# A change to a kernel

A Trainium2 kernel in raw Bass. Each change is traced through the code before it is run; then its result is given, and at the end why.

## The inputs

From the reference program:

~~~python
D_MODEL = 1024
BATCH = 1
SEQ = 512
DEPTH = 2
MEM_LEN = 256
ROPE_THETA = 10000.0
EPS = 1e-6
Q_BLOCK = 128
MAX_POS_OFFSET = 4096
DIFF_HEADS = 8
DIFF_HEAD_DIM = 64
DIFF_V_DIM = 2 * DIFF_HEAD_DIM
DIFF_QK_W = DIFF_HEADS * 2 * DIFF_HEAD_DIM
DIFF_V_W = DIFF_HEADS * DIFF_V_DIM
MLA_HEADS = 8
MLA_Q_LORA = 384
MLA_KV_LORA = 256
MLA_NOPE_DIM = 64
MLA_ROPE_DIM = 32
MLA_V_DIM = 64
MLA_QK_DIM = MLA_NOPE_DIM + MLA_ROPE_DIM
MLA_V_W = MLA_HEADS * MLA_V_DIM
CROSS_HEADS = 4
CROSS_HEAD_DIM = 128
CROSS_W = CROSS_HEADS * CROSS_HEAD_DIM
N_BRANCHES = 3
D_FF = 4 * D_MODEL
IN_SIZES = (DIFF_QK_W, DIFF_QK_W, DIFF_V_W, MLA_Q_LORA, MLA_KV_LORA + MLA_ROPE_DIM, CROSS_W, N_BRANCHES * D_MODEL)
IN_WIDTH = sum(IN_SIZES)
D_MIX = D_MODEL
W_GROUP = D_MIX // 4
HEAD_DIM = 64
ROT_DIM = HEAD_DIM // 4
ROPE_THETA_2 = 500000.0
DSA_HEADS = W_GROUP // HEAD_DIM
IDX_HEADS = 8
IDX_DIM = 32
IDX_ROT = IDX_DIM // 4
DSA_TOPK = 256
NSA_HEADS = W_GROUP // HEAD_DIM
CMP_LEN = 32
def setup_inputs(seed=0):
    out = dict(first_inputs(seed))
    for name, value in second_inputs(seed + 1).items():
        if name != "x":
            out[name + "_2"] = value
    return out
def setup_inputs(seed=0):
    import zlib
    import numpy as np
    out = dict(_drawn_inputs(seed))
    spreads = {}
    factors = {'g_mix': 4.753,
     'b_gate': 8.0,
     'diff_q_gain': 8.0,
     'diff_k_gain': 7.863,
     'diff_lambda': 3.702,
     'diff_out_gain': 7.744,
     'mla_qa_gain': 8.0,
     'mla_kva_gain': 8.0,
     'mla_q_gain': 8.0,
     'mla_k_gain': 8.0,
     'mem_gain': 8.0,
     'cross_q_gain': 8.0,
     'cross_k_gain': 8.0,
     'g_mlp': 2.876,
     'pe_cmp_2': 64.0,
     'norm_w_2': 4.89,
     'w_cmp_k_2': 8.0,
     'w_cmp_v_2': 3.893,
     'pool_scale_2': 8.0}
    for name, (base, spread) in spreads.items():
        noise = np.random.default_rng([zlib.crc32(name.encode()), seed]).standard_normal(out[name].shape)
        drawn = base * np.exp(spread * noise) if base else spread * noise
        out[name] = __import__('jax').numpy.asarray(drawn.astype(out[name].dtype))
    for name, factor in factors.items():
        out[name] = (out[name] * factor).astype(out[name].dtype)
    return out
~~~

## The kernel

This version passes the check below. Parts that the changes do not touch are left out, as marked.

~~~python
from contextlib import ExitStack
import math
import numpy as np
import concourse.bass as bass
from concourse import mybir
F32 = mybir.dt.float32
BF16 = mybir.dt.bfloat16
F32R = mybir.dt.float32r
I32 = mybir.dt.int32
ALU = mybir.AluOpType
ACT = mybir.ActivationFunctionType
AX = mybir.AxisListType
P = 128
SEQ, D, DEPTH, MEM = 512, 1024, 2, 256
TT = SEQ // P
KC = D // P
W512 = 512
EPS = 1e-6
NEG = -1e30
MARK = -3e38
DH, DHD = 8, 64
# ... lines 22 to 28 left out
NCMP, CLEN, CSTR = 31, 32, 16
# ... lines 30 to 42 left out
class Order:
    def __init__(self, groups):
        self.groups = groups
        self.names = list(groups)
        hosts = [n for n in self.names if "inside" not in groups[n] and "beside" not in groups[n]]
        self.half = {n: k % 2 for k, n in enumerate(hosts)}
        self.half |= {n: self.half[groups[n]["beside"]] for n in self.names if "beside" in groups[n]}
        self.half |= {n: 1 - self.half[groups[n]["inside"]] for n in self.names if n not in self.half}
    def index(self, name):
        return self.names.index(name)
    def emptied(self, name):
        upto = self.names[:self.index(name) + 1]
        return (sum(self.groups[n]["by"] == "act" for n in upto),
                sum(self.groups[n]["by"] == "dve" for n in upto))
def program(nc, io, out):
    ctx = ExitStack()
    with ctx:
        def sb(name, shape, dt=F32):
            return ctx.enter_context(nc.sbuf_tensor(name, shape, dt))
        def sem(name):
            return ctx.enter_context(nc.semaphore(name))
# ... lines 64 to 71 left out
            "parts": sb("weight_parts", [P, PARTS, 2, W512], F32R),
            "zero": sb("zero", [P, 1]),
            "warm": sb("warm", [P, 1]),
            "x_squares": sb("x_squares", [P, 3, TT]),
            "probs": sb("probs", [P, 3, 2, W512]),
            "probs_t": sb("probs_key_major", [P, 2, 2, W512]),
            "ident": sb("ident", [P, P]),
            "ident16": sb("ident16", [P, P], BF16),
            "causal16": sb("causal16", [P, P], BF16),
            "causal": sb("causal", [P, P]),
            "cmp16": sb("cmp_mask16", [P, TT, NCMP], BF16),
            "rope": sb("rope_tables", [P, TT, 96]),
            "small": sb("small", [P, 2128]),
# ... lines 85 to 89 left out
        for name, where, at, chunks, width in (("memt", "outs_at", 4096, KC, MEM), ("ot", "arena_at", 0, 16, SEQ),
                                               ("ut", "arena_at", 0, 16, SEQ), ("latt", "outs_at", 0, 5, SEQ),
                                               ("mrg", "outs_at", 0, KC, SEQ)):
            m[name] = [nc.alloc_sbuf_tensor_at(f"{name}_{part}", [P, chunks, width], F32R,
# ... lines 94 to 103 stand in the diff
            signals[n]["slab_landed"] = [sem(f"slab_landed{i}_{n}") for i in range(SLOTS)]
        layer_sems = range(signals[0]["slab_high"].num, signals[-1]["slab_landed"][-1].num + 1)
        run_layers(nc, block_one, io, m, signals)
        nc.gpsimd.sem_clear(layer_sems)
        nc.all_engine_barrier()
        run_layers(nc, block_two, io, m, signals)
def run_layers(nc, make, io, m, signals):
# ... lines 111 to 113 left out
    with nc.Block() as block:
        @block.sync
        def _(sp):
            for part in layers:
                part.program["sync"](sp)
        @block.gpsimd
        def _(pool):
            for part in layers:
                part.program["gpsimd"](pool)
        @block.tensor
        def _(pe):
            for part in layers:
                part.program["tensor"](pe)
        @block.scalar
        def _(act):
            for part in layers:
                part.program["scalar"](act)
        @block.vector
# ... lines 132 to 208 stand in the diff
    "high_written",
    "banks_full",
    "act_emptied", "dve_emptied",
    "mean_squares", "roots",
    "small_loaded",
    "h_normed", "h_normed_act", "row_scaled", "row_squares", "x_added", "tile_full",
# ... lines 215 to 221 stand in the diff
TWO_SEMS = (
    "index_relu", "index_added", "a_ready", "b_ready", "blocks_ready", "cmp_ready", "chosen", "pooled",
    "w_small", "pool_mixed", "gated",
    "gain_landed", "left_gained", "rooted", "row_ready", "left_out", "right_out", "stored",
)
class Programs:
    def __init__(self, layer):
        self.layer, self.program = layer, {}
# ... lines 230 to 239 left out
class Layer:
    def __init__(self, nc, m, s, groups, layer, prev):
        self.nc, self.m, self.s, self.groups, self.layer, self.prev = nc, m, s, groups, layer, prev
        self.order = Order(groups)
        self.slabs = slabs_of(groups)
        self.slab_at = {key: n for n, key in enumerate(self.slabs)}
        self.last = [None, None]
        self.highs = 0
        self.high_by_act = ()
        self.first_wait = {}
    def banks(self, name):
        k = self.order.half[name]
        return self.m["ps"][:, 4 * k + (2 if "beside" in self.groups[name] else 0):4 * k + 4, :]
    def last_before(self, n, of):
        return max(k for k in range(len(self.prev.slabs)) if k % of == n % of)
# ... lines 255 to 262 stand in the diff
                sp.wait_ge(self.prev.s["slab_split"], self.last_before(n, SLOTS) + 1)
            c0, width = g["cols"]
            r0, per = g.get("row0", 0) + k * P, per_slab(g)
            src = g["w"][self.layer:self.layer + 1, r0:r0 + per * P, c0:c0 + width]
            sp.dma_start(self.m["ring"][:, n % SLOTS, 0:per * width].rearrange("p (k n) -> p k n", k=per),
                         src.rearrange("a (k p) n -> p (a k) n", p=P)).then_inc(self.s["slab_landed"][n % SLOTS], 16)
# ... lines 269 to 285 left out
    def split_slabs(self, pool, between=None):
        for n, (name, k) in enumerate(self.slabs):
            if between and (name, k) in between:
                between[name, k]()
            raw, high, low = self.parts_of(n)
            if n not in self.high_by_act:
                self.wait_slab(pool, n)
                self.nc.gpsimd.tensor_tensor(high, raw, self.m["zero"][:].broadcast_to([P, raw.shape[1]]),
                                             ALU.add).then_inc(self.s["slab_high"], 1)
            pool.wait_ge(self.s["slab_high"], n + 1)
            self.nc.gpsimd.tensor_tensor(low, raw, high.bitcast(F32), ALU.subtract).then_inc(self.s["slab_split"], 1)
    def write_slab_highs(self, act, numbers):
        for n in numbers:
            raw, high, _ = self.parts_of(n)
            self.wait_slab(act, n)
            act.wait_ge(self.s["slab_high"], n)
            self.nc.scalar.activation(high, raw, ACT.Copy).then_inc(self.s["slab_high"], 1)
    def emptied(self, eng, name):
        a, d = self.order.emptied(name)
        if a:
            eng.wait_ge(self.s["act_emptied"], a)
        if d:
            eng.wait_ge(self.s["dve_emptied"], d)
    def begin(self, pe, name):
        half = self.order.half[name]
        if "beside" not in self.groups[name]:
            if self.last[half]:
# ... lines 313 to 315 left out
        self.last[half] = name
        if half in self.first_wait:
            pe.wait_ge(*self.first_wait.pop(half))
    def attend(self, pe, A, lo, hi, before_turns=None, projection=None, finished=None, every=1):
# ... lines 320 to 329 left out
        parts = [(0, A.scores), (3, A.turn), (4, A.weight)]
# ... lines 331 to 341 left out
    def project(self, pe, name, act, before=None):
        self.begin(pe, name)
        g, banks, parts = self.groups[name], self.banks(name), self.m["parts"]
        width, chunks, at = g["cols"][1], g["chunks"], g.get("at", 0)
        per = per_slab(g)
        for k in range(0, chunks, per):
            n = self.slab_at[name, k]
            if before and k in before:
                before[k]()
            tiles = g.get("tiles", TT) if g["major"] == "token" else width // P
            if "by_tile" in g and k + per == chunks:
                self.last_slab_by_tile(pe, g, n, k, banks, act).then_inc(self.s["banks_full"], 1)
                break
            for i, (a, b) in enumerate(((0, 0), (1, 0), (0, 1))):
                if i != 1:
                    pe.wait_ge(self.s["slab_split" if b else "slab_high"], n + 1)
                for j in range(per):
                    w, h = parts[:, n % PARTS, b, j * width:(j + 1) * width], act[a][:, at + k + j, :]
                    ends = dict(start=k + j == 0 and i == 0, stop=k + j == chunks - 1 and i == 2)
                    for t in range(tiles):
                        cut = slice(t * P, (t + 1) * P)
                        if g["major"] == "token":
                            last = self.nc.tensor.matmul(banks[:, t, 0:width], h[:, cut], w, **ends)
                        else:
                            last = self.nc.tensor.matmul(banks[:, t, :], w[:, cut], h, **ends)
            last.then_inc(self.s["banks_full" if k + per == chunks else "parts_free"], 1)
# ... lines 368 to 376 left out
    def turn(self, pe, name, tiles, per_bank=W512):
        self.begin(pe, name)
        banks = self.banks(name)
        for bank, col, src in tiles:
# ... lines 381 to 383 left out
                last = self.nc.tensor.transpose(dst, src, self.m["ident"][:])
            else:
                last = self.nc.tensor.matmul(dst, src, self.m["ident"][:], start=True, stop=True)
# ... lines 387 to 405 left out
    def add_left(self, dve, name, junk, scale=None):
        v, x, sq = self.nc.vector, self.m["x"], self.m["x_squares"]
# ... lines 408 to 411 left out
            v.tensor_tensor(x[:, :, 0:W512], self.banks(name), x[:, :, 0:W512], ALU.add).then_inc(self.s["dve_emptied"], 1)
# ... lines 413 to 416 left out
    def add_right(self, dve, name, times, scale=None):
# ... lines 418 to 432 left out
        x, sq = self.m["x"], self.m["x_squares"]
# ... lines 434 to 438 left out
        v, sq = self.nc.vector, self.m["x_squares"]
# ... lines 440 to 456 left out
    def norm_last(self, act, stat, rows, dst):
        act.wait_ge(self.s["row_scaled"], 1)
        t = TT - 1
        self.nc.scalar.activation(dst[:, t, :], rows[:, t, :], ACT.Copy, scale=stat[:, t:t + 1]).then_inc(self.s["h_normed_act"], 1)
# ... lines 461 to 464 left out
    def full(self, eng, name):
        eng.wait_ge(self.s["banks_full"], self.order.index(name) + 1)
    def write_high(self, name, pieces):
        self.full(self.nc.scalar, name)
        for high, low, src, gain in pieces:
            self.nc.scalar.activation(high, src, ACT.Copy, scale=gain).then_inc(self.s["high_written"], 1)
    def write_low(self, name, pieces, per_bank=1):
        for i, (high, low, src, gain) in enumerate(pieces):
            if i % per_bank == 0:
                self.highs += per_bank
                self.nc.vector.wait_ge(self.s["high_written"], self.highs)
            last = self.nc.vector.scalar_tensor_tensor(low, src, gain, high.bitcast(F32), ALU.mult, ALU.subtract)
        last.then_inc(self.s["dve_emptied"], 1)
class Attention:
    def __init__(self, nc, m, s, units):
        self.nc, self.m, self.s, self.units = nc, m, s, units
    def round(self, i, lo, hi, parts, ahead=0):
# ... lines 482 to 491 left out
        return self.m["probs"][:, u % 3, :, 0:32 * a["tiles"]].rearrange("p j (t n) -> p j t n", n=32)[:, :, :, 0:a["width"]]
    def scores_by_tile(self, u):
        pe, a, last = self.nc.tensor, self.units[u], None
        out = [self.m["ps"][:, 2 * (u % 2) + j, 0:32 * a["tiles"]].rearrange("p (t n) -> p t n", n=32)[:, :, 0:a["width"]] for j in range(2)]
        for j in range(2):
            pe.matmul(out[j], self.m["ident16"][:], a["mask"][0][:], start=True, stop=False)
        for t in range(a["tiles"]):
# ... lines 499 to 506 left out
        src = self.m["ps"][:, 2 * (u % 2):2 * (u % 2) + 2, 0:32 * a["tiles"]].rearrange("p j (t n) -> p j t n", n=32)[:, :, :, 0:a["width"]]
        out = a["stats"][:, 0]
        v.tensor_reduce(out, src, AX.X, ALU.max, negate=True)
# ... lines 510 to 512 left out
        v.tensor_tensor(self.by_tile(u), src, bc(out, [P, 2, a["tiles"], a["width"]], 3), ALU.add).then_inc(self.s["maxed"], 1)
# ... lines 514 to 525 left out
        v.tensor_tensor(p_, p_, bc(r, [P, 2, a["tiles"], a["width"]], 3), ALU.mult).then_inc(self.s["scaled"], 1)
    def turn_by_tile(self, u):
        pe, a, last = self.nc.tensor, self.units[u], None
# ... lines 529 to 533 left out
            for t in range(a["tiles"]):
# ... lines 535 to 537 left out
        pe, a, last = self.nc.tensor, self.units[u], None
        pe.wait_ge(self.s["turned_copied"], u + 1)
        for j in range(2):
            last = pe.matmul(self.m["ps"][64 * j:64 * (j + 1), a["bank"], 0:a["tiles"] * P], a["v"][j],
                             self.m["probs_t"][0:a["width"], u % 2, j, 0:a["tiles"] * P], start=True, stop=False)
# ... lines 543 to 549 left out
        if "tiles" in a:
# ... lines 551 to 563 left out
        if "tiles" in a:
# ... lines 565 to 591 left out
        if "tiles" in a:
# ... lines 593 to 595 left out
        blocks, rows = max(1, a["n"] // P), min(P, a["n"])
# ... lines 597 to 628 left out
        if "tiles" in a:
# ... lines 630 to 652 left out
        if "tiles" in a:
# ... lines 654 to 657 left out
        last = dve.tensor_reduce(out, self.m["ps"][:, 2 * (u % 2):2 * (u % 2) + 2, 0:a["n"]],
                                 AX.X, ALU.max, negate=True)
        last.then_inc(self.s["maxed"], 1)
    def exp(self, u):
# ... lines 662 to 665 left out
        if "tiles" in a:
            act.activation(self.by_tile(u), self.by_tile(u), ACT.Exp).then_inc(self.s["exped"], 1)
            return
        for j in range(2):
            last = act.activation(self.m["probs"][:, u % 3, j, 0:a["n"]],
                                  self.m["ps"][:, 2 * (u % 2) + j, 0:a["n"]], ACT.Exp,
                                  bias=self.m["negmax"][:, u % 4, j:j + 1],
                                  accum_out=self.m["rowsum"][:, u % 8, j:j + 1])
        last.then_inc(self.s["exped"], 1)
    def copy(self, u):
# ... lines 676 to 679 left out
        rows, width = min(P, a["n"]), max(P, a["n"])
        if "tiles" in a:
            rows, width = a["width"], P * a["tiles"]
        if "joined" in a:
            act.activation(self.m["probs_t"][:, u % 2, 0, 0:width], self.m["ps"][:, 4 + u % 2, 0:width],
                           ACT.Copy).then_inc(self.s["turned_copied"], 1)
            return
        act.activation(self.m["probs_t"][0:rows, u % 2, :, 0:width], self.m["ps"][0:rows, 4:6, 0:width],
                       ACT.Copy).then_inc(self.s["turned_copied"], 1)
def view(buf, at, *shape):
    size = int(np.prod(shape))
    names = "abcd"[:len(shape)]
    flat = buf[:, at:at + size]
    if len(shape) == 1:
        return flat
    return flat.rearrange(f"p ({' '.join(names)}) -> p {' '.join(names)}",
                          **{n: x for n, x in zip(names[1:], shape[1:])})
class Columns:
    def __init__(self, buf):
        self.buf, self.at = buf, 0
    def take(self, *shape):
        got = view(self.buf, self.at, *shape)
        self.at += int(np.prod(shape))
        assert self.at <= self.buf.shape[1], self.at
        return got
# ... lines 705 to 708 left out
def block_one(nc, io, m, s, layer, prev):
    tok = lambda w, c0, width, chunks=KC, by="act", **kw: dict(w=w, cols=(c0, width), chunks=chunks, major="token", by=by, **kw)
    feat = lambda w, c0, chunks=KC, by="act", **kw: dict(w=w, cols=(c0, W512), chunks=chunks, major="feature", by=by, **kw)
    turned, parts = dict(by="act"), dict(by="dve")
    w_in = io["w_in"]
    groups = {
        **({} if layer else {"mem_t": dict(parts, inside="mk")}),
        "h_t0": dict(parts, inside="mk"), "mk": tok(io["w_mem_kv"], 0, W512, tiles=2),
        "h_t1": dict(parts, inside="mv"),
        "mv": tok(io["w_mem_kv"], W512, W512, tiles=2, beside="mk"),
        "xq": tok(w_in, C_XQ, W512),
        "dq0": tok(w_in, 0, W512, by="dve"), "xq_t": dict(turned, inside="dq1"), "mk_t": dict(turned, inside="dq1"),
        "dq1": tok(w_in, W512, W512, by="dve"), "dk0": tok(w_in, 2 * W512, W512, by="dve"), "dk1": tok(w_in, 3 * W512, W512),
        "lat0": tok(w_in, C_LAT, LATW // 2),
        "d_t0": dict(turned, inside="lat1"), "d_t1": dict(turned, inside="lat1"), "d_t2": dict(turned, inside="lat1"),
        "d_t3": dict(turned, inside="lat1"), "lat1": tok(w_in, C_LAT + LATW // 2, LATW // 2),
        "lat_t0": dict(parts, inside="dv0"), "lat_t1": dict(parts, inside="dv0"), "dv0": tok(w_in, C_DV, W512),
# ... lines 726 to 746 left out
    for f in range(2):
# ... lines 748 to 751 left out
        for half in range(2):
            groups[f"down{f}{half}"] = tok(io["w_mlp2"], half * W512, W512, FF // P // 2, by="dve", row0=f * FF // 2,
                                         **(dict(by_tile=True) if f and half else {}))
    L = Layer(nc, m, s, groups, layer, prev)
    full = L.full
    mk0, mv0 = L.slab_at["mk", 0], L.slab_at["mv", 0]
# ... lines 758 to 763 stand in the diff
    dv = view(arena, 16384, TT, D)
    memx = view(m["probs"][:].rearrange("p a b n -> p (a b n)"), 0, 2, D)
    memt, latt, ot, mrg, ut = m["memt"], m["latt"], m["ot"], m["mrg"], m["ut"]
    xq = view(arena, 12288, TT, W512)
    mk = view(arena, 14336, 2, W512)
    hn = view(arena, 16384, TT, D)
    xqt = view(arena, 16384, CH, SEQ)
    mkt = view(arena, 18432, CH, MEM)
    mv = view(arena, 19456, 2, W512)
# ... lines 773 to 784 left out
    sq = view(outs, 0, 4 * W512)
# ... lines 786 to 794 left out
    scratch = tabs.rearrange("p k t g d -> p (k t g d)")
    st_mem, st_h, st_d, st_lat, st_o = c.take(2), c.take(TT), c.take(TT, 32), c.take(TT, 2), c.take(TT, DH)
# ... lines 797 to 824 left out
    A = Attention(nc, m, s, units)
# ... lines 826 to 828 left out
    small = [
# ... lines 830 to 845 left out
    n_small, n_first = 16 * len(small), 1 if layer else 2
    def four(name, dst, at, gains, width=SEQ):
        return [(dst[0][:, at + c, :], dst[1][:, at + c, :], L.banks(name)[:, c, 0:width], gains(at + c)) for c in range(4)]
    col = lambda buf: (lambda k: buf[:, k:k + 1])
    split = {name: [(memt[0][:, c, :], memt[1][:, c, :], L.banks(name)[:, c // 2, (c % 2) * MEM:(c % 2 + 1) * MEM],
# ... lines 851 to 857 left out
    block = Programs(L)
    if True:
        @block.sync
        def _(sp):
# ... lines 862 to 868 stand in the diff
                pool.wait_ge(s["mla_scales"], 1)
                for src, st in ((qm, st_qm), (km, st_km)):
# ... lines 871 to 883 stand in the diff
                pe.wait_ge(s["h_normed_act"], 1)
                L.turn(pe, f"h_t{k}", [(c, t * P, hn[:, t, (4 * k + c) * P:(4 * k + c + 1) * P]) for c in range(4) for t in range(TT)])
            if layer:
# ... lines 887 to 895 stand in the diff
                pe.wait_ge(s["cross_normed"], 1)
                L.turn(pe, "xq_t", [(h, t * P, xq[:, t, h * P:(h + 1) * P]) for h in range(CH) for t in range(TT)])
            def turn_mk():
                L.turn(pe, "mk_t", [(h, t * P, mk[:, t, h * P:(h + 1) * P]) for h in range(CH) for t in range(2)])
# ... lines 900 to 936 left out
            L.project(pe, "wo0", mrg, {4 * k: lambda k=k: pe.wait_ge(s["merged"], k + 1) for k in range(2)})
# ... lines 938 to 942 left out
            def turn_left():
                L.emptied(pe, "wo0")
                turn_x(L.banks("wo0"), 0).then_inc(s["left_turned"], 1)
# ... lines 946 to 949 left out
            for f in range(2):
                for j in range(ups):
                    if f == j == 0:
                        L.project(pe, "up00", ht, {0: lambda: pe.wait_ge(s["left_split"], 1), 2: turn_right,
# ... lines 954 to 961 left out
        def _(act):
            a = nc.scalar
            emptied, root = s["act_emptied"], [0]
            def load_small(which):
                with nc.allow_non_contiguous_dma("vectors of a layer, four bytes each"):
                    for dst, src in which:
                        act.dma_start(dst, src).then_inc(s["small_loaded"], 16)
            load_small(small[:n_first])
            def roots(buf):
                root[0] += 1
                act.wait_ge(s["mean_squares"], root[0])
                a.activation(buf, buf, ACT.Sqrt).then_inc(s["roots"], 1)
            squares = [0]
            def square(name, tiles=TT):
                if squares[0]:
                    act.wait_ge(s["squares_used"], squares[0])
                squares[0] += 1
                a.activation(sq[:, 0:tiles * W512].rearrange("p (t n) -> p t n", t=tiles), L.banks(name)[:, 0:tiles, :],
                             ACT.Square).then_inc(s["squares"], 1)
            def empty(name, dst, tiles=4, width=W512):
                full(act, name)
                a.activation(dst, L.banks(name)[:, 0:tiles, 0:width], ACT.Copy).then_inc(emptied, 1)
            def scaled(name, pieces):
                full(act, name)
# ... lines 986 to 995 stand in the diff
            def high_of(name, pieces):
                full(act, name)
                for k in pieces:
# ... lines 999 to 1017 stand in the diff
            empty("xq", xq)
            roots(st_cross)
            act.wait_ge(s["lam_dots"], 1)
            a.activation(dots, dots, ACT.Exp).then_inc(s["lam_exps"], 1)
            act.wait_ge(s["small_loaded"], n_small)
            def after(g, name, following):
                first = L.slab_at[following, 0] if following else 0
                highs = (lambda a, b: L.write_slab_highs(act, range(first + a, first + b))) if following in led else lambda a, b: None
# ... lines 1026 to 1039 left out
            def square_last():
                act.wait_ge(s["squares_used"], squares[0])
                squares[0] += 1
                a.activation(sq[:, 0:TT * W512].rearrange("p (t n) -> p t n", t=TT), qk[:, :, 3 * W512:],
                             ACT.Square).then_inc(s["squares"], 1)
# ... lines 1045 to 1056 left out
            a.activation(latkv, L.banks("lat1")[:, :, rest:LATW // 2], ACT.Copy).then_inc(emptied, 1)
# ... lines 1058 to 1078 left out
            def round_out(u):
                act.wait_ge(s["weighted"], u + 1)
                h, i = units[u]["pair"], units[u]["i"]
                a.activation(od[:, i, h * P:(h + 1) * P], ps[:, 6 + u % 2, 0:P], ACT.Copy,
                             scale=m["recip"][:, u % 8, 0:1]).then_inc(s["finished"], 1)
# ... lines 1084 to 1116 left out
            for f in range(2):
                if layer == 0 and f == 1:
                    roots(st_mem)
                    act.wait_ge(s["next_gain_loaded"], 16)
                    L.write_high("next_mem_t", split["next_mem_t"])
                for j in range(ups):
                    k = f * ups + j
                    if layer == k == 0:
                        with nc.allow_non_contiguous_dma("gains of the next layer, four bytes each"):
                            act.dma_start(*mem_gain(1)).then_inc(s["next_gain_loaded"], 16)
                    full(act, f"up{f}{j}")
                    if k >= 2:
                        act.wait_ge(s["dve_emptied"], L.order.emptied(f"up{(k - 2) // ups}{(k - 2) % ups}")[1])
# ... lines 1130 to 1134 left out
                    a.activation(ut[0][:, 4 * j:4 * j + 4, :], r, ACT.Copy).then_inc(s["high_written"], 1)
            L.square_right(act, 2, hn)
        @block.vector
        def _(dve):
            v = nc.vector
            norm, used = [0], [0]
            def rstd(buf, sizes):
# ... lines 1142 to 1146 left out
                dve.wait_ge(s["roots"], norm[0])
# ... lines 1148 to 1151 left out
            def head_sums(dst, tiles, heads, width):
                used[0] += 1
                dve.wait_ge(s["squares"], used[0])
                v.tensor_reduce(dst, sq[:, 0:tiles * heads * width].rearrange("p (t h d) -> p t h d", t=tiles, h=heads),
                                AX.X, ALU.add).then_inc(s["squares_used"], 1)
            def scale_mem():
                dve.wait_ge(s["roots"], norm[0])
                v.reciprocal(st_mem, st_mem)
                v.drain()
                for t in range(2):
                    last = v.tensor_scalar(memx[:, t, :], memx[:, t, :], st_mem[:, t:t + 1], None, ALU.mult)
                last.then_inc(s["mem_normed"], 1)
            def mean_mem(src):
# ... lines 1165 to 1181 stand in the diff
            v.drain()
            v.tensor_reduce(dots, lamw, AX.X, ALU.add).then_inc(s["lam_dots"], 1)
            v.tensor_scalar(qkg[:, 0, :], qkg[:, 0, :], DHD ** -0.5, None, ALU.mult)
            v.drain()
# ... lines 1186 to 1199 left out
            dve.wait_ge(s["lam_exps"], 1)
# ... lines 1201 to 1205 left out
            def rope_diff(g, source):
                stat = st_d[:, :, 8 * g:8 * (g + 1)]
                turns = [view(outs, 2048 + 1024 * k, TT, 8, 32) for k in range(2)]
                dst = qk[:, :, W512 * g:W512 * (g + 1)].rearrange("p t (h d) -> p t h d", h=8)
# ... lines 1210 to 1213 left out
                def products():
                    head_sums(stat, TT, 8, DHD)
                    v.drain()
                    v.tensor_scalar(stat, stat, 1.0 / DHD, EPS, ALU.mult, ALU.add).then_inc(s["mean_squares"], 1)
# ... lines 1218 to 1225 left out
                    if g < 3:
                        last.then_inc(s["dve_emptied"], 1)
                    dve.wait_ge(s["roots"], norm[0])
# ... lines 1229 to 1336 left out
                    v.tensor_tensor(ot[1][:, chunk, :], ps[:, units[u]["bank"], :], ot[0][:, chunk, :].bitcast(F32),
                                    ALU.subtract).then_inc(s["finished"], 1)
# ... lines 1339 to 1353 left out
                    v.tensor_tensor(merging if b == 0 else gated, L.banks(name), g, ALU.mult).then_inc(s["dve_emptied"], 1)
# ... lines 1355 to 1400 left out
def block_two(nc, io, m, s, layer, prev):
    w_in, x, ht, arena, outs, ps, ident = io["w_in_2"], m["x"], m["ht"], m["arena"], m["outs"], m["ps"], m["ident"]
    tok = lambda w, c0, width, by="act": dict(w=w, cols=(c0, width), chunks=KC, major="token", by=by)
# ... lines 1404 to 1406 left out
    groups = {
        "h_t0": by_dve, "h_t1": by_dve,
        "za0": tok(w_in, 0, A_W // 2), "za1": tok(w_in, A_W // 2, A_W // 2),
        "zb0": tok(w_in, Z_B, B_W // 2),
        "a_t0": dict(turned, inside="zb1"), "a_t1": dict(turned, inside="zb1"), "zb1": tok(w_in, Z_B + B_W // 2, B_W // 2),
        "ix10": dict(turned, inside="ag"), "ix11": dict(turned, inside="ag"), "ag": feat(Z_AGATE, 256),
# ... lines 1413 to 1419 left out
    L = Layer(nc, m, s, groups, layer, prev)
    full = L.full
# ... lines 1422 to 1437 left out
    hn = view(outs, 0, TT, D)
# ... lines 1439 to 1448 left out
    st_h, sg, top8 = c.take(TT), c.take(TT, 12), c.take(8)
    units = []
    rows = (slice(0, 64), slice(64, 128))
    for p2 in range(2):
        gates = sg[:, :, 6 * p2:6 * p2 + 6].rearrange("p i (j k) -> p k j i", j=2)
        shared = dict(pair=p2, bank=6 + p2, room=0, chunk=2 + p2)
        units.append(dict(shared, kind=0, i=0, n=TT * NCMP, tiles=TT, width=NCMP, mask=(m["cmp16"], 0), last=False,
                          q=[qbt[r, p2, :] for r in rows], k=[kcmpt[r, :] for r in rows], v=[vcmp[0:NCMP, 0:HD2]] * 2,
                          gate=gates[:, 0], stats=tile_stats[:, p2]))
        for i in (3, 0, 2, 1):
            n = (i + 1) * P
            q = [qbt[r, p2, i * P:(i + 1) * P] for r in rows]
            causal = (m["causal16"][:], i * P)
# ... lines 1462 to 1474 left out
    A = Attention(nc, m, s, units)
# ... lines 1476 to 1478 left out
    small = [(norm_w, one("norm_w_2").rearrange("a (c p) -> p (a c)", p=P))]
# ... lines 1480 to 1489 left out
    split = [[(ht[0][:, 4 * k + j, :], ht[1][:, 4 * k + j, :], L.banks(f"h_t{k}")[:, j, :], norm_w[:, 4 * k + j:4 * k + j + 1])
              for j in range(4)] for k in range(2)]
    final = layer == DEPTH - 1
    gain, left_mean = view(dup.rearrange("p k t n -> p (k t n)"), 0, D), top8[:, 0:TT]
    y, x_gained = view(arena, TT * D, TT, D), view(arena, 2 * TT * D, TT, W512)
    block = Programs(L)
    if True:
        @block.sync
        def _(sp):
# ... lines 1499 to 1505 stand in the diff
                    sp.wait_ge(s["right_out"], t + 1)
                    sp.dma_start(io["out"][0, t * P:(t + 1) * P, :], y[:, t, :]).then_inc(s["stored"], 16)
                sp.wait_ge(s["stored"], 16 * TT)
        @block.gpsimd
        def _(pool):
# ... lines 1511 to 1553 left out
        def _(pe):
# ... lines 1555 to 1619 left out
            def empty(name, pieces):
                full(act, name)
                for dst, src, func, scale in pieces:
                    last = a.activation(dst, src, func, scale=scale)
                last.then_inc(done, 1)
# ... lines 1625 to 1740 left out
                v.tensor_tensor(work[:, n - P:n], score[:, n - P:n], m["causal"][:], ALU.add)
                v.drain()
                def take():
                    v.max(top8, work[:, 0:n])
                    v.drain()
                    v.match_replace(work[:, 0:n], top8, work[:, 0:n], MARK)
                    v.drain()
# ... lines 1748 to 1772 left out
                    v.tensor_tensor(new, ps[:, unit["bank"], :], fm[:, chunk, :], ALU.mult)
# ... lines 1774 to 1802 left out
            v.tensor_scalar(left_mean, m["x_squares"][:, 0, :], 1.0 / D, EPS, ALU.mult, ALU.add)
# ... lines 1804 to 1821 left out
    causal = np.where(np.arange(P)[None, :] <= q[:, None], 0.0, NEG).astype(f)
# ... lines 1823 to 1829 left out
        ang = pos.astype(f)[:, None] * inv[None, :]
        return np.concatenate([np.cos(ang), np.sin(ang)], axis=1).astype(f)
# ... lines 1832 to 1859 left out
~~~

## The check

Each version is built for the chip and then run in the instruction-level simulator with its race detector on. The run must end, and the outputs must be finite and agree with the reference within bounds. A version can fail by a data race, a semaphore race, a deadlock, NaN or inf, wrong values, a read of memory that it has not written, or a refusal by the build. The simulator fills memory that was never written with NaN and refuses most reads of bytes that still belong to an earlier tile.

## Change 1, to the kernel above

~~~diff
--- before.py
+++ after.py
@@ -94,10 +94,8 @@
                                                offset=m[where] + 4 * (at + k * chunks * width))
                        for k, part in enumerate(("high", "low"))]
         m["ps"] = ctx.enter_context(nc.psum_tensor("ps", [P, 8, W512], F32))
-        loaded, x_landed, angles, sines = (sem(n) for n in ("inputs_loaded", "x_landed", "angles_ready", "sines_ready"))
         io["out"] = out
-        mem_landed, mem_squared = sem("mem_landed"), sem("mem_squared")
-        prologue(nc, io, m, loaded, x_landed, angles, sines, mem_landed, mem_squared)
+        m["opening"] = Opening(nc, io, m, sem)
         signals = []
         for n in range(DEPTH):
             signals.append({name: sem(f"{name}_{n}") for name in SHARED_SEMS + ONE_SEMS + TWO_SEMS})
@@ -132,77 +130,85 @@
         def _(dve):
             for part in layers:
                 part.program["vector"](dve)
-def prologue(nc, io, m, loaded, x_landed, angles, sines, mem_landed, mem_squared):
-    small, rope = m["small"], m["rope"]
-    pos_i = small[:, 0:TT].bitcast(I32)
-    pos_f = small[:, TT:2 * TT]
-    freq = small[:, 16:64]
-    ang = small[:, 64:256].rearrange("p (t f) -> p t f", t=TT)
-    turns = small[:, 256:448].rearrange("p (t f) -> p t f", t=TT)
-    red = small[:, 448:832].rearrange("p (t f) -> p t f", t=TT)
-    masks = small[:, 832:832 + P + TT * NCMP]
-    C1 = 6.28125
-    C2 = float(np.float32(2 * math.pi - C1))
-    C3 = float(np.float32(2 * math.pi - C1 - C2))
-    MAGIC = 1.5 * 2 ** 23
-    PI = float(np.nextafter(np.float32(math.pi), np.float32(0)))
-    with nc.Block() as block:
-        @block.sync
-        def _(sp):
-            sp.dma_start(m["ident"][:], io["c_ident"]).then_inc(loaded, 16)
-            sp.dma_start(masks, io["c_masks"]).then_inc(loaded, 16)
-            sp.dma_start(freq, io["c_freq"].partition_broadcast(P)).then_inc(loaded, 16)
-            with nc.allow_non_contiguous_dma("positions, four bytes each"):
-                sp.dma_start(pos_i, io["positions"].rearrange("a (t p) -> p (a t)", p=P)).then_inc(loaded, 16)
-            sp.dma_start(view(m["probs"][:].rearrange("p a b n -> p (a b n)"), 0, 2, D),
-                         io["mem"].rearrange("a (t p) d -> p (a t) d", p=P)).then_inc(mem_landed, 16)
-            for t in range(2, TT):
-                sp.dma_start(m["x"][:, t, :], io["x"][0, t * P:(t + 1) * P, :]).then_inc(x_landed, 16)
-        @block.vector
-        def _(dve):
-            v = nc.vector
-            dve.wait_ge(loaded, 4 * 16)
-            v.memset(m["zero"][:], 0.0)
-            v.tensor_copy(m["ident16"][:], m["ident"][:])
-            v.tensor_copy(m["causal"][:], masks[:, 0:P])
-            v.tensor_copy(m["causal16"][:], masks[:, 0:P])
-            v.tensor_copy(m["cmp16"][:], masks[:, P:].rearrange("p (t n) -> p t n", t=TT))
-            v.tensor_copy(pos_f, pos_i)
+class Opening:
+    def __init__(self, nc, io, m, sem):
+        self.nc, self.io, self.m = nc, io, m
+        self.ident_landed, self.mem_landed, self.x_landed, self.consts_landed = (
+            sem(n) for n in ("ident_landed", "mem_landed", "x_landed", "consts_landed"))
+        self.mem_split, self.angles, self.sines = sem("mem_split"), sem("angles_ready"), sem("sines_ready")
+        scratch = Columns(view(m["arena"], 4096, 2048))
+        self.pos_i = scratch.take(TT).bitcast(I32)
+        self.pos_f = scratch.take(TT)
+        self.freq = scratch.take(48)
+        self.ang, self.turns = scratch.take(TT, 48), scratch.take(TT, 48)
+        self.red = scratch.take(TT, 96)
+        self.masks = scratch.take(P + TT * NCMP)
+        self.mem = view(m["probs"][:].rearrange("p a b n -> p (a b n)"), 0, 2, D)
+    def load_first(self, sp):
+        sp.dma_start(self.m["ident"][:], self.io["c_ident"]).then_inc(self.ident_landed, 16)
+        for t in range(2):
+            sp.dma_start(self.mem[:, t, :], self.io["mem"][0, t * P:(t + 1) * P, :]).then_inc(self.mem_landed, 16)
+    def load_rest(self, sp):
+        for t in range(TT):
+            sp.dma_start(self.m["x"][:, t, :], self.io["x"][0, t * P:(t + 1) * P, :]).then_inc(self.x_landed, 16)
+        sp.dma_start(self.masks, self.io["c_masks"]).then_inc(self.consts_landed, 16)
+        sp.dma_start(self.freq, self.io["c_freq"].partition_broadcast(P)).then_inc(self.consts_landed, 16)
+        with self.nc.allow_non_contiguous_dma("positions, four bytes each"):
+            sp.dma_start(self.pos_i, self.io["positions"].rearrange("a (t p) -> p (a t)", p=P)).then_inc(self.consts_landed, 16)
+    def square_x(self, dve):
+        v, m = self.nc.vector, self.m
+        v.memset(m["x_squares"][:, 1, :], 0.0)
+        for t in range(TT):
+            dve.wait_ge(self.x_landed, 16 * (t + 1))
+            rows = m["x"][:, t, :]
+            v.scalar_tensor_tensor(view(m["arena"], t * D, D), rows, 1.0, rows, ALU.mult, ALU.mult,
+                                   accum_out=m["x_squares"][:, 0, t:t + 1])
+        v.drain()
+    def square_mem(self, act):
+        for t in range(2):
+            act.wait_ge(self.mem_landed, 32)
+            last = self.nc.scalar.activation(view(self.m["arena"], 8192 + t * D, D), self.mem[:, t, :], ACT.Square,
+                                             accum_out=self.m["x_squares"][:, 2, t:t + 1])
+        return last
+    def reduce_angles(self, dve):
+        v, m = self.nc.vector, self.m
+        ang, turns, red = self.ang, self.turns, self.red
+        C1 = 6.28125
+        C2 = float(np.float32(2 * math.pi - C1))
+        C3 = float(np.float32(2 * math.pi - C1 - C2))
+        MAGIC = 1.5 * 2 ** 23
+        PI = float(np.nextafter(np.float32(math.pi), np.float32(0)))
+        dve.wait_ge(self.ident_landed, 16)
+        dve.wait_ge(self.consts_landed, 3 * 16)
+        v.tensor_copy(m["ident16"][:], m["ident"][:])
+        v.tensor_copy(m["causal"][:], self.masks[:, 0:P])
+        v.tensor_copy(m["causal16"][:], self.masks[:, 0:P])
+        v.tensor_copy(m["cmp16"][:], self.masks[:, P:].rearrange("p (t n) -> p t n", t=TT))
+        v.tensor_copy(self.pos_f, self.pos_i)
+        v.drain()
+        v.tensor_tensor(ang, self.pos_f.unsqueeze(2).broadcast_to([P, TT, 48]),
+                        self.freq.unsqueeze(1).broadcast_to([P, TT, 48]), ALU.mult)
+        v.drain()
+        for k, shift in ((0, 0.25), (1, 0.0)):
+            r = red[:, :, 48 * k:48 * (k + 1)]
+            v.tensor_scalar(turns, ang, 1 / (2 * math.pi), shift, ALU.mult, ALU.add)
             v.drain()
-            v.tensor_tensor(ang, pos_f.unsqueeze(2).broadcast_to([P, TT, 48]),
-                            freq.unsqueeze(1).broadcast_to([P, TT, 48]), ALU.mult)
+            v.tensor_scalar(turns, turns, MAGIC, None, ALU.add)
             v.drain()
-            for k, shift in ((0, 0.25), (1, 0.0)):
-                r = red[:, :, 48 * k:48 * (k + 1)]
-                v.tensor_scalar(turns, ang, 1 / (2 * math.pi), shift, ALU.mult, ALU.add)
-                v.drain()
-                v.tensor_scalar(turns, turns, MAGIC, None, ALU.add)
-                v.drain()
-                v.tensor_scalar(turns, turns, MAGIC, None, ALU.subtract)
-                v.drain()
-                for i, c in enumerate((C1, C2, C3)):
-                    v.scalar_tensor_tensor(r, turns, -c, ang if i == 0 else r, ALU.mult, ALU.add)
-                    v.drain()
-                if k == 0:
-                    v.tensor_scalar(r, r, math.pi / 2, None, ALU.add)
-                    v.drain()
-                v.tensor_scalar(r, r, PI, -PI, ALU.min, ALU.max)
-                v.drain()
-            v.memset(m["x_squares"][:, 1, :], 0.0).then_inc(angles, 1)
-        @block.scalar
-        def _(act):
-            for t in range(2):
-                act.dma_start(m["x"][:, t, :], io["x"][0, t * P:(t + 1) * P, :]).then_inc(x_landed, 16)
-            act.wait_ge(mem_landed, 16)
-            for t in range(2):
-                nc.scalar.activation(view(m["arena"], 8192 + t * D, D), view(m["probs"][:].rearrange("p a b n -> p (a b n)"), t * D, D),
-                                     ACT.Square, accum_out=m["x_squares"][:, 2, t:t + 1])
-            act.wait_ge(x_landed, 16 * TT)
-            for t in range(TT):
-                nc.scalar.activation(view(m["arena"], t * D, D), m["x"][:, t, :], ACT.Square, accum_out=m["x_squares"][:, 0, t:t + 1])
-            act.wait_ge(angles, 1)
-            nc.scalar.activation(rope[:], red, ACT.Sin)
-            nc.scalar.drain().then_inc(sines, 1)
+            v.tensor_scalar(turns, turns, MAGIC, None, ALU.subtract)
+            v.drain()
+            for i, c in enumerate((C1, C2, C3)):
+                v.scalar_tensor_tensor(r, turns, -c, ang if i == 0 else r, ALU.mult, ALU.add)
+                v.drain()
+            if k == 0:
+                v.tensor_scalar(r, r, math.pi / 2, None, ALU.add)
+                v.drain()
+            last = v.tensor_scalar(r, r, PI, -PI, ALU.min, ALU.max)
+            v.drain()
+        last.then_inc(self.angles, 1)
+    def make_sines(self, act):
+        act.wait_ge(self.angles, 1)
+        self.nc.scalar.activation(self.m["rope"][:], self.red, ACT.Sin).then_inc(self.sines, 1)
 SHARED_SEMS = (
     "slab_high", "slab_split",
     "parts_free",
@@ -215,7 +221,7 @@
     "scores", "maxed", "exped", "scaled", "turned", "turned_copied", "weighted", "finished",
 )
 ONE_SEMS = (
-    "squares", "squares_used", "next_mem_loaded", "next_gain_loaded", "lam_dots", "lam_exps",
+    "mem_squared", "squares", "squares_used", "next_mem_loaded", "next_gain_loaded", "lam_dots", "lam_exps",
     "mem_normed", "cross_normed", "latent_normed", "diff_roped", "mla_roped", "mla_scales",
     "outs_ready", "merging_done", "merged_high", "merged", "left_turned", "left_split",
 )
@@ -255,8 +261,8 @@
     def load_slabs(self, sp, between=None):
         for n, (name, k) in enumerate(self.slabs):
             g = self.groups[name]
-            if between and k == 0 and name in between:
-                between[name]()
+            if between and (name, k) in between:
+                between[name, k]()
             if n >= SLOTS:
                 sp.wait_ge(self.s["slab_split"], n - SLOTS + 1)
             elif self.prev:
@@ -758,6 +764,7 @@
     highs_mem = range(mk0 + 3, mv0 + KC)
     led = ("dq1", "dk0", "dk1")
     L.high_by_act = set(highs_mem) | {L.slab_at[name, 0] + k for name in led for k in range(KC)}
+    start = m["opening"]
     x, ht, arena, outs, ps, ident = m["x"], m["ht"], m["arena"], m["outs"], m["ps"], m["ident"]
     qk = view(arena, 0, TT, 2048)
     qkt = view(arena, 8192, 16, SEQ)
@@ -862,7 +869,11 @@
             def load_next_mem():
                 sp.wait_ge(s["merged"], 2)
                 sp.dma_start(memx, io["mem"].rearrange("a (t p) d -> p (a t) d", p=P)).then_inc(s["next_mem_loaded"], 16)
-            L.load_slabs(sp, {} if layer else {"up01": load_next_mem})
+            if layer:
+                L.load_slabs(sp)
+            else:
+                start.load_first(sp)
+                L.load_slabs(sp, {("mk", 2): lambda: start.load_rest(sp), ("up01", 0): load_next_mem})
         @block.gpsimd
         def _(pool):
             def scale_mla():
@@ -871,13 +882,20 @@
                     for t in range(TT):
                         nc.gpsimd.tensor_tensor(src[:, t], src[:, t], bc(st[:, t, :], [P, MH, MQK], 2),
                                                 ALU.mult).then_inc(s["mla_roped"], 1)
+            if not layer:
+                nc.gpsimd.memset(m["zero"][:], 0.0)
+                nc.gpsimd.drain()
             L.split_slabs(pool, {("gate00", 0): scale_mla})
         @block.tensor
         def _(pe):
             def when_emptied(first, second):
                 return {0: lambda: L.emptied(pe, first), 4: lambda: L.emptied(pe, second)}
             def turn_mem(name):
-                pe.wait_ge(s["mem_normed"], 2 if name == "next_mem_t" else 1)
+                if name == "next_mem_t":
+                    pe.wait_ge(s["mem_normed"], 2)
+                else:
+                    pe.wait_ge(start.ident_landed, 16)
+                    pe.wait_ge(start.mem_landed, 2 * 16)
                 L.turn(pe, name, [(c // 2, (c % 2) * MEM + t * P, memx[:, t, c * P:(c + 1) * P]) for c in range(KC) for t in range(2)])
             def turn_h(k):
                 pe.wait_ge(s["h_normed"], TT - 1)
@@ -887,9 +905,12 @@
                 prev.emptied(pe, "next_mem_t")
             else:
                 turn_mem("mem_t")
-                L.emptied(pe, "mem_t")
-            L.project(pe, "mk", memt, {7: lambda: turn_h(0)})
-            L.project(pe, "mv", memt, {5: lambda: turn_h(1)})
+            if layer:
+                L.project(pe, "mk", memt, {7: lambda: turn_h(0)})
+                L.project(pe, "mv", memt, {5: lambda: turn_h(1)})
+            else:
+                L.project(pe, "mk", memt, {k: lambda k=k: pe.wait_ge(start.mem_split, k + 1) for k in range(KC)})
+                L.project(pe, "mv", memt, {2: lambda: turn_h(0), 6: lambda: turn_h(1)})
             L.project(pe, "xq", ht, when_emptied("h_t0", "h_t1"))
             L.project(pe, "dq0", ht)
             def turn_xq():
@@ -986,10 +1007,9 @@
                 for dst, bank, rows, width, gain in pieces:
                     last = a.activation(dst, L.banks(name)[0:rows, bank, 0:width], ACT.Copy, scale=gain)
                 last.then_inc(emptied, 1)
-            if not layer:
-                roots(st_mem)
-            roots(st_h)
-            L.norm_last(act, st_h, x, hn)
+            if layer:
+                roots(st_h)
+                L.norm_last(act, st_h, x, hn)
             act.wait_ge(s["small_loaded"], n_first * 16)
             if not layer:
                 L.write_high("mem_t", split["mem_t"])
@@ -999,19 +1019,45 @@
                     high, low, src, gain = split[name][k]
                     a.activation(high, src, ACT.Copy, scale=gain).then_inc(s["high_written"], 1)
             L.write_slab_highs(act, range(mk0 + 3, mv0))
-            for k in range(4):
-                L.write_slab_highs(act, [mv0 + k])
-                high_of("h_t0", [k])
-            L.write_slab_highs(act, [mv0 + 4])
-            L.write_slab_highs(act, [mv0 + 5, mv0 + 6])
-            high_of("h_t1", [0])
-            L.write_slab_highs(act, [mv0 + 7])
-            high_of("h_t1", [1, 2, 3])
-            full(act, "mk")
-            square("mk", 2)
-            empty("mk", mk, 2)
-            full(act, "mv")
-            empty("mv", mv, 2)
+            if layer:
+                for k in range(4):
+                    L.write_slab_highs(act, [mv0 + k])
+                    high_of("h_t0", [k])
+                L.write_slab_highs(act, [mv0 + 4])
+                L.write_slab_highs(act, [mv0 + 5, mv0 + 6])
+                high_of("h_t1", [0])
+                L.write_slab_highs(act, [mv0 + 7])
+                high_of("h_t1", [1, 2, 3])
+                full(act, "mk")
+                square("mk", 2)
+                empty("mk", mk, 2)
+                full(act, "mv")
+                empty("mv", mv, 2)
+            else:
+                L.write_slab_highs(act, [mv0])
+                roots(st_h)
+                L.norm_last(act, st_h, x, hn)
+                L.write_slab_highs(act, [mv0 + 1, mv0 + 2])
+                for k in range(4):
+                    L.write_slab_highs(act, [mv0 + 3 + k])
+                    high_of("h_t0", [k])
+                L.write_slab_highs(act, [mv0 + 7])
+                high_of("h_t1", range(4))
+                start.square_mem(act).then_inc(s["mem_squared"], 1)
+                roots(st_mem)
+                act.wait_ge(s["mem_normed"], 1)
+                full(act, "mk")
+                squares[0] += 1
+                for t in range(2):
+                    last = a.activation(sq[:, t * W512:(t + 1) * W512], L.banks("mk")[:, t, :], ACT.Square,
+                                        scale=st_mem[:, t:t + 1])
+                last.then_inc(s["squares"], 1)
+                for name, dst in (("mk", mk), ("mv", mv)):
+                    full(act, name)
+                    for t in range(2):
+                        last = a.activation(dst[:, t, :], L.banks(name)[:, t, :], ACT.Copy, scale=st_mem[:, t:t + 1])
+                    last.then_inc(emptied, 1)
+                start.make_sines(act)
             load_small(small[n_first:])
             full(act, "xq")
             square("xq")
@@ -1165,17 +1211,27 @@
                 v.tensor_scalar(st_mem, src, 1.0 / D, EPS, ALU.mult, ALU.add).then_inc(s["mean_squares"], 1)
                 norm[0] += 1
             if not layer:
-                mean_mem(m["x_squares"][:, 2, 0:2])
+                dve.wait_ge(s["small_loaded"], n_first * 16)
+                for high, low, src, gain in split["mem_t"]:
+                    L.highs += 1
+                    dve.wait_ge(s["high_written"], L.highs)
+                    v.scalar_tensor_tensor(low, src, gain, high.bitcast(F32), ALU.mult, ALU.subtract).then_inc(start.mem_split, 1)
+                v.drain().then_inc(s["dve_emptied"], 1)
+                start.square_x(dve)
             L.row_scales(dve, st_h)
-            if not layer:
-                scale_mem()
             norm[0] += 1
             L.norm_first(dve, st_h, norm[0], x, hn)
             dve.wait_ge(s["small_loaded"], n_first * 16)
-            if not layer:
-                L.write_low("mem_t", split["mem_t"], per_bank=2)
             for name in ("h_t0", "h_t1"):
                 L.write_low(name, split[name])
+            if not layer:
+                dve.wait_ge(s["mem_squared"], 1)
+                mean_mem(m["x_squares"][:, 2, 0:2])
+                dve.wait_ge(s["roots"], norm[0])
+                v.reciprocal(st_mem, st_mem)
+                v.drain().then_inc(s["mem_normed"], 1)
+                start.reduce_angles(dve)
+                dve.wait_ge(start.sines, 1)
             dve.wait_ge(s["small_loaded"], n_small)
             v.tensor_tensor(lamw[:, 0, :], lamv[:, 0, :], lamv[:, 1, :], ALU.mult)
             v.tensor_tensor(lamw[:, 1, :], lamv[:, 2, :], lamv[:, 3, :], ALU.mult)
@@ -1499,7 +1555,7 @@
             def load_gain():
                 L.emptied(sp, "b_t0")
                 sp.dma_start(gain, io["final_norm_w_2"].partition_broadcast(P)).then_inc(s["gain_landed"], 16)
-            L.load_slabs(sp, {"wo0": load_gain} if final else {})
+            L.load_slabs(sp, {("wo0", 0): load_gain} if final else {})
             if final:
                 for t in range(TT):
                     sp.wait_ge(s["left_out"], t + 1)
~~~

### Trace

1. Hunks in order.
   - `program`: `prologue` goes; `m["opening"] = Opening(nc, io, m, sem)` allocates seven semaphores.
   - `Opening`: constants and angle scratch move from `small` to arena columns 4096..6143; the loads split into `load_first` and `load_rest`; the x squares move to the vector engine.
   - `ONE_SEMS`: adds `mem_squared`.
   - `load_slabs`: `between` is keyed by (name, k).
   - Block one, sync: x and constant loads sit before slab ("mk", 2).
   - Pool: memset of `zero`, then drain.
   - PE: layer 0 turns raw mem; `turn_h(0)` and `turn_h(1)` both move into `mv`.
   - Scalar: new layer 0 order, with `st_mem` scaling after the projection.
   - Vector: mem lows signal `mem_split`; x squares, mean of mem and angles follow.
   - Block two: key `("wo0", 0)`.

2. Scratch size. The takes are 4 + 4 + 48 + 192 + 192 + 384 + (128 + 4·31 = 252) = 1076, under 2048. x squares are written to arena 0..4095 and mem squares to 8192..10239, so neither meets 4096..6143. `hn` starts at 16384. The space closes.

3. `zero`. Pool writes it, then `nc.gpsimd.drain()`, and the printed reader is Pool's own `split_slabs`. `tensor_tensor` on Pool with `zero` broadcast follows the drain. Closed.

4. Mem loads. Two DMAs increment `mem_landed` by 16 each. PE waits `2 * 16` and `square_mem` waits 32: both the total, which only both full completions reach. `consts_landed` has three DMAs and a wait of `3 * 16`, again the total. `ident_landed` has one DMA and a wait of 16. All three close on the total.

5. x loads. `load_rest` issues, with nothing between them, four DMAs of x rows, each `.then_inc(self.x_landed, 16)`. `square_x` runs `dve.wait_ge(self.x_landed, 16 * (t + 1))`: 16, 32, 48, 64. Is 16 reached only by the DMA of t = 0? `load_rest` holds no wait between issues, so all four may be in flight. The Trainium skill's DMA page says that a DMA's increment is the sum of per-engine +1 writes, that completion is not FIFO per issuing engine, and that two DMAs in flight sharing a semaphore can let a wait pass on the later one's early increments. At t = 0 the value 16 can be ten engines of row tile 0 plus six of tile 1. At t = 1, 32 can likewise mix in tiles 2 and 3. Only t = 3, at 64, is the total. The deleted code waited only `16 * TT`. Three of the four waits can therefore be met by different increments. This is a finding: a semaphore race, which also leaves the read of `m["x"][:, t, :]` unordered with its load.

6. `banks_full` numbers. `full` waits for `self.order.index(name) + 1`, and the order is the dict order, unchanged: mem_t, h_t0, mk, h_t1, mv. The waits are 1, 2, 3, 4, 5. PE in layer 0 now runs mem_t, mk (with only `mem_split` waits between), then mv with `turn_h(0)` at k = 2 and `turn_h(1)` at k = 6. `project` increments `banks_full` at mk's last chunk, taking it to 2. Assuming that the turn's unseen closing lines increment it too, h_t0 makes 3, h_t1 makes 4 and mv makes 5.

7. What does that do to `high_of("h_t0", [0])`? It calls `full(act, "h_t0")`, a wait of 2, which mk's completion meets. The preceding act work is `write_slab_highs` of mv0+3. Its wait for a free part is not printed, but it can concern only an earlier slab. `norm_last` gives PE the row it needs to start the turn, not the reverse. No printed wait makes act follow the h_t0 transposes. As far as printed, act can read the first bank of that half while PE writes it, or while it still holds mem_t. That would be a second finding, a PSUM data race, if no wait left out of the print prevents it. The wait for h_t1 (4) and the later wait for mk (3) happen to hold.

8. Does `turn_h(0)` itself start properly? `begin` uses the previous occupant of the half, mem_t, and `v.drain().then_inc(s["dve_emptied"], 1)` supplies the one dve increment that the order counts for mem_t. Its exact wait is left out, but the count agrees.

9. Deadlock check. Sync: slabs 0 and 1, then x, constants, slab 2 onward. Act: mem highs need mem_t's banks (1), from PE after ident and mem land. DVE follows with eight lows, `mem_split` 1..8, and PE's mk chunk k waits k + 1. Then `square_x`, `row_scales`, and act's `roots(st_h)` after mv0. PE needs mv0 and mv0+1 before `turn_h(0)`; act issues mv0+1 and mv0+2 after `norm_last`. DVE's h_t0 lows wait on `high_written`. No cycle shows in the printed lines; the wait for a free part is not printed.

10. Late scaling. `square_mem` is act, with `mem_squared` on its second square; DVE waits 1 before `mean_mem`. DVE's `mean_mem` raises `mean_squares` to 2 and `norm[0]` to 2; act's `roots(st_mem)` is its second call and waits 2. The reciprocal is drained with `mem_normed` 1, and act waits for it before scaling. `turn_mem("next_mem_t")` still waits 2. The row scale commutes through the projection, so the arithmetic agrees. `squares[0]` rises by one without a wait, and it is the first square. Closed.

11. Sines. DVE's clamp ends in a drain, but `last.then_inc(self.angles, 1)` sits on the instruction of the second pass itself, so it fires on completion. Act reads `red` after `angles`, and DVE waits `sines` before going on. The scratch in use, arena 4096..5171, is `qk` territory, first rewritten later by DVE work behind that wait in program order. Closed as far as printed.

12. Weighing. The x waits at 16, 32 and 48 come before the row statistics, on every schedule, and each can be met by another load's increments. The early read of h_t0's banks, if it is possible, comes afterwards, once mk is complete, because act reaches it only past `roots(st_h)`, which itself needs `square_x`. The forecast is a semaphore race on `x_landed` met first, with the PSUM data race on h_t0 as the main alternative.

Verdict before the run: it fails with a semaphore race (chance of passing: 4 in 100).

### Result

The version failed with a data race.

~~~text
PsumBankConflict: PSUM bank conflict (core 0): DVE READ(ps) and the earlier Activation READ(ps) both use PSUM bank 4, partitions 0-31, and nothing orders them: the earlier instruction is Activation instruction #4 and engine DVE is only synchronized with Activation instructions through #3.
Prior Instruction I-15923 : ACT Activation out=[dt.float32r@memt_high_49_set+256:[[2048, 128], [1, 256]]] in=[dt.float32@ps_set+2304:[[4096, 128], [1, 256]], 0, dt.float32@small_set+17:[[2128, 128], [1, 1]], 0] func=ActivationFunctionType.Copy  update:S[high_written_0]++1
Current Instruction I-17759 : DVE TensorScalarPtr wait:S[high_written_0]>=1 out=[dt.float32r@memt_low_50_set:[[2048, 128], [1, 256]]] in=[dt.float32@ps_set+2048:[[4096, 128], [1, 256]], dt.float32@small_set+16:[[2128, 128], [1, 1]], dt.float32@memt_high_49_set:[[2048, 128], [1, 256]]] op0=AluOpType.mult reverse0=False op1=AluOpType.subtract reverse1=False apply_transpose=False is_tensor_scalar_addr=False is_scalar_tensor_tensor=True is_tensor_tensor_scan=False negate_second_output=False  update:S[mem_split]++1
~~~

## Why change 1 failed

Another version passed the same check. Against the failing version (the hunks that bear on the fault; one other is left out):

~~~diff
--- before.py
+++ after.py
@@ -133,8 +133,8 @@
 class Opening:
     def __init__(self, nc, io, m, sem):
         self.nc, self.io, self.m = nc, io, m
-        self.ident_landed, self.mem_landed, self.x_landed, self.consts_landed = (
-            sem(n) for n in ("ident_landed", "mem_landed", "x_landed", "consts_landed"))
+        self.ident_landed, self.mem_landed, self.consts_landed = (sem(n) for n in ("ident_landed", "mem_landed", "consts_landed"))
+        self.x_landed = [sem(f"x_landed{t}") for t in range(TT)]
         self.mem_split, self.angles, self.sines = sem("mem_split"), sem("angles_ready"), sem("sines_ready")
         scratch = Columns(view(m["arena"], 4096, 2048))
         self.pos_i = scratch.take(TT).bitcast(I32)
@@ -150,7 +150,7 @@
             sp.dma_start(self.mem[:, t, :], self.io["mem"][0, t * P:(t + 1) * P, :]).then_inc(self.mem_landed, 16)
     def load_rest(self, sp):
         for t in range(TT):
-            sp.dma_start(self.m["x"][:, t, :], self.io["x"][0, t * P:(t + 1) * P, :]).then_inc(self.x_landed, 16)
+            sp.dma_start(self.m["x"][:, t, :], self.io["x"][0, t * P:(t + 1) * P, :]).then_inc(self.x_landed[t], 16)
         sp.dma_start(self.masks, self.io["c_masks"]).then_inc(self.consts_landed, 16)
         sp.dma_start(self.freq, self.io["c_freq"].partition_broadcast(P)).then_inc(self.consts_landed, 16)
         with self.nc.allow_non_contiguous_dma("positions, four bytes each"):
@@ -159,7 +159,7 @@
         v, m = self.nc.vector, self.m
         v.memset(m["x_squares"][:, 1, :], 0.0)
         for t in range(TT):
-            dve.wait_ge(self.x_landed, 16 * (t + 1))
+            dve.wait_ge(self.x_landed[t], 16)
             rows = m["x"][:, t, :]
             v.scalar_tensor_tensor(view(m["arena"], t * D, D), rows, 1.0, rows, ALU.mult, ALU.mult,
                                    accum_out=m["x_squares"][:, 0, t:t + 1])
@@ -719,8 +719,9 @@
     w_in = io["w_in"]
     groups = {
         **({} if layer else {"mem_t": dict(parts, inside="mk")}),
-        "h_t0": dict(parts, inside="mk"), "mk": tok(io["w_mem_kv"], 0, W512, tiles=2),
-        "h_t1": dict(parts, inside="mv"),
+        **({"h_t0": dict(parts, inside="mk")} if layer else {}),
+        "mk": tok(io["w_mem_kv"], 0, W512, tiles=2),
+        **({} if layer else {"h_t0": dict(parts, inside="mv", alone=True)}), "h_t1": dict(parts, inside="mv", alone=not layer),
         "mv": tok(io["w_mem_kv"], W512, W512, tiles=2, beside="mk"),
         "xq": tok(w_in, C_XQ, W512),
         "dq0": tok(w_in, 0, W512, by="dve"), "xq_t": dict(turned, inside="dq1"), "mk_t": dict(turned, inside="dq1"),
@@ -1212,9 +1213,10 @@
                 norm[0] += 1
             if not layer:
                 dve.wait_ge(s["small_loaded"], n_first * 16)
-                for high, low, src, gain in split["mem_t"]:
-                    L.highs += 1
-                    dve.wait_ge(s["high_written"], L.highs)
+                for k, (high, low, src, gain) in enumerate(split["mem_t"]):
+                    if k % 2 == 0:
+                        L.highs += 2
+                        dve.wait_ge(s["high_written"], L.highs)
                     v.scalar_tensor_tensor(low, src, gain, high.bitcast(F32), ALU.mult, ALU.subtract).then_inc(start.mem_split, 1)
                 v.drain().then_inc(s["dve_emptied"], 1)
                 start.square_x(dve)
~~~

`mem_t` packs two pieces into each PSUM bank: its source is `L.banks(name)[:, c // 2, (c % 2) * MEM:(c % 2 + 1) * MEM]` with MEM 256. Act writes the highs piece by piece, each with one `high_written`. The changed vector loop adds `L.highs += 1` per piece and waits for that count. With `high_written` at 1, DVE reads piece 0 while Act may still read piece 1.

The message's offsets agree: 2048 is the start of bank 4 (4 · 512), and 2304 is 256 columns into the same bank. Act instruction #4 is piece 1, and DVE is ordered only through #3. Pieces 2, 4 and 6 have the same gap.

The passing kernel was protected by `L.write_low("mem_t", split["mem_t"], per_bank=2)`, which this change removed. The repair restores that with `if k % 2 == 0: L.highs += 2`: DVE enters a bank only after both highs of it are written, so Act is then a bank ahead. This cures the fault.

The deciding rule is the Trainium skill's PSUM page: two engines on one bank and quadrant collide, reads against reads and disjoint columns included. A chip would be harmed where the two reads overlap in time: for that the page reports error 1004 and mostly wrong read data. Not run on a chip.

The trace in hindsight. Step 9 ran these lines, "DVE follows with eight lows, `mem_split` 1..8", but only for deadlock. Step 8 checked the emptied count. Neither asked which bank each low reads while Act writes the next high. The deleted `per_bank=2`, the new `L.highs += 1` and the printed `c // 2` gave the answer.

Step 12 then ranked `x_landed` first, though the lows precede `start.square_x(dve)` on the vector engine.

The finding of step 5 holds as far as the code is printed, though no run shows it; step 7 rests on the wait for a free part and the closing lines of `turn`, which are left out. Step 1 has a slip that does not matter here: `turn_h(1)` already stood in `mv`, at chunk 5, and only moves to chunk 6. Step 5: shared increments can meet 16, 32 and 48. The passing version does not have this, since each row tile has its own semaphore and waits for 16. Step 7: `full` waits 2 for h_t0 while `mk` is the second group PE completes. The passing version lists h_t0 after `mk`, so its wait becomes 3.

To carry over. When a change replaces a helper call such as `per_bank=2` with a written-out loop, map each piece to its PSUM bank and check that the wait covers every piece the other engine still reads in that bank, reads against reads included.
